# A change to a kernel

A Trainium2 kernel in Tile. Each change is traced through the code before it is run; then its result is given, and at the end why.

## The inputs

From the reference program:

~~~python
D_MODEL = 1024
BATCH = 1
SEQ = 512
DEPTH = 1
D_MIX = D_MODEL
DIFF_WIDTH = D_MIX // 2
DIFF_HEADS = 4
DIFF_QK_DIM = 64
DIFF_V_DIM = DIFF_WIDTH // DIFF_HEADS
NSA_WIDTH = D_MIX - DIFF_WIDTH
NSA_HEADS = 8
NSA_HEAD_DIM = NSA_WIDTH // NSA_HEADS
NSA_KV_HEADS = 2
NSA_GROUP = NSA_HEADS // NSA_KV_HEADS
CMP_BLOCK = 32
CMP_STRIDE = 16
CMP_HIDDEN = 256
SEL_BLOCK = 64
SEL_TOPK = 8
N_LOCAL_BLOCKS = 2
FORCE_BONUS = 1000.0
WINDOW = 512
Q_BLOCK = 128
SEL_Q_BLOCK = 32
RMS_EPS = 1e-6
NEG_BIG = -1e30
COL_DIFF_Q = DIFF_HEADS * 2 * DIFF_QK_DIM
COL_DIFF_K = DIFF_HEADS * 2 * DIFF_QK_DIM
COL_DIFF_V = DIFF_WIDTH
COL_DIFF_Z = DIFF_WIDTH
COL_NSA_Q = NSA_WIDTH
COL_NSA_KV = 6 * NSA_KV_HEADS * NSA_HEAD_DIM
COL_NSA_Z = NSA_WIDTH
COL_NSA_GATE = 3 * NSA_HEADS
IN_COLS = COL_DIFF_Q + COL_DIFF_K + COL_DIFF_V + COL_DIFF_Z + COL_NSA_Q + COL_NSA_KV + COL_NSA_Z + COL_NSA_GATE
D_CONV = 512
CONV_K = 3
N_HEADS = 8
HEAD_DIM = 64
D_ATTN = N_HEADS * HEAD_DIM
N_IDX_HEADS = 8
def setup_inputs(seed=0):
    out = dict(first_inputs(seed))
    for name, value in second_inputs(seed + 1).items():
        if name != "x":
            out[name + "_2"] = value
    return out
def setup_inputs(seed=0):
    import zlib
    import numpy as np
    out = dict(_drawn_inputs(seed))
    spreads = {}
    factors = {'norm_g': 2.673,
     'diff_q_norm_g': 4.71,
     'diff_k_norm_g': 5.756,
     'diff_lambda_q1': 34.09,
     'diff_lambda_k2': 3.112,
     'diff_subln_g': 4.824,
     'nsa_q_norm_g': 8.0,
     'nsa_k_norm_g': 8.0,
     'cmp_pos': 3.667,
     'cmp_b1': 8.0,
     'g_mix_2': 2.696,
     'b_gate_2': 8.0,
     'g_ffn_2': 11.792,
     'g_final_2': 7.745,
     'rel_bias_2': 3.434}
    for name, (base, spread) in spreads.items():
        noise = np.random.default_rng([zlib.crc32(name.encode()), seed]).standard_normal(out[name].shape)
        drawn = base * np.exp(spread * noise) if base else spread * noise
        out[name] = __import__('jax').numpy.asarray(drawn.astype(out[name].dtype))
    for name, factor in factors.items():
        out[name] = (out[name] * factor).astype(out[name].dtype)
    return out
~~~

## The kernel

This version passes the check below. Parts that the changes do not touch are left out, as marked.

~~~python
import contextlib
import heapq
import math
import concourse.bass as bass
import concourse.tile as tile
from concourse import mybir
from concourse.masks import make_identity
F32 = mybir.dt.float32
F32R = mybir.dt.float32r
AF = mybir.ActivationFunctionType
OP = mybir.AluOpType
AX = mybir.AxisListType.X
P = 128
T = 512
NT = 4
D = 1024
EPS = 1e-6
NEG = -1e30
TAKEN = -3e38
D_FF = 2816
# ... lines 21 to 27 stand in the diff
CMPAT = 1
ORDER = "dk0 dQ0 kvc dv0 nQ0:01 nkv0:01 dz nkv1 nz nQ1 dQ1 dk1 dv1"
POOL = {"s": 3, "d": 0, "n": 1, "i": 2, "t": 3, "b": 1, "f": 1}
WARM = 24
XP = 2
SPLITS = 3000
BOTH = 0
TAIL = {"d": 1, "n": 0, "b": 2, "c": 0}
BUFS = {"k8": 13, "k4": 13, "k2": 19, "kh": 4, "sm": 28}
def span(i):
    return (i + 1) * P
class Kernel:
    def __init__(self, tc, pool, psum, dram, h):
        self.tc = tc
        self.nc = tc.nc
        self.pool = pool
        self.psum = psum
        self.dram = dram
        self.h = h
        self.clock = 0.0
        self.pending = []
        self.tails = []
        self.serial = 0
        self.queue = []
        self.after = None
        self.busy = False
        self.done = set()
        self.units = []
        self.raws = {}
        self.parts = {}
        self.loaded = 0
        self.split = 0
        self.taken = 0
        self.phase = "s"
        self.credit = 0.0
        self.filling = False
    def t(self, cls, shape, dt=F32, name="w"):
        return self.pool.tile(shape, dt, name=name, tag=cls, bufs=BUFS[cls])
    def const(self, shape, name, dt=F32):
        return self.pool.tile(shape, dt, name=name, tag="c_" + name, bufs=1)
    def ps(self, shape, dt=F32, name="ps"):
        return self.psum.tile(shape, dt, name=name, tag="ps", bufs=8)
    def spend(self, ns):
        self.clock += ns
# ... lines 72 to 74 left out
        while self.pending and self.pending[0][0] <= self.clock:
# ... lines 76 to 80 left out
    def defer(self, ns, fn, tag=None):
        heapq.heappush(self.pending, (self.clock + ns, self.serial, tag, fn))
        self.serial += 1
    def flush(self, tag=None):
        was, self.busy = self.busy, True
        while True:
            due = [e for e in self.pending if tag is None or e[2] == tag]
            if not due:
                break
            e = min(due, key=lambda e: e[:2])
            self.pending.remove(e)
            heapq.heapify(self.pending)
            e[3]()
        self.busy = was
    def drain(self, tag=None):
        while any(tag is None or e[2] == tag for e in self.pending):
            if not self.step():
                self.advance()
    def dense(self, tag, gen):
        self.queue.append((tag, gen, self.after))
    def step(self):
        while self.queue:
            tag, gen, after = self.queue[0]
            if after is not None and after not in self.done:
                return False
            try:
                next(gen)
                return True
            except StopIteration:
                self.queue.pop(0)
                self.done.add(tag)
        return False
    def later(self, fn, keep):
        self.tails.append(fn)
        while len(self.tails) > keep:
            self.tails.pop(0)()
        return fn
    def settle(self, fn=None):
        while self.tails if fn is None else fn in self.tails:
            self.tails.pop(0)()
    def fill(self, ns):
        self.credit = min(self.credit + ns, ns + 1300)
        while self.credit > 0 and self.queue:
            self.filling = True
            went = self.step()
            self.filling = False
            if not went:
                break
    def ensure(self, *tags):
        for tag in tags:
            while tag not in self.done:
                assert self.step() or tag in self.done, tag
            self.drain(tag) if DRAIN else self.flush(tag)
# ... lines 134 to 140 left out
    def mm3(self, out, a, b, start, stop):
        (ah, al), (bh, bl) = a, b
        self.mm(out, ah, bh, start, False)
        self.mm(out, ah, bl, False, False)
        self.mm(out, al, bh, False, stop)
    def tr(self, out, in_, ident):
        self.nc.tensor.transpose(out, in_, ident)
        self.cost = getattr(self, "cost", 0.0) + (56.0 if in_.dtype == F32R else 109.0)
    def tick(self):
        c, self.cost = getattr(self, "cost", 0.0), 0.0
        if self.filling and not self.busy:
            self.credit -= c
        self.spend(c)
    def unit(self, srcs, nk, n, cls="k4", ns=5160.0):
        self.units.append((srcs, nk, n, cls, ns))
    def _load(self):
        srcs, nk, n, cls, _ = self.units[self.loaded]
        raw = self.t(cls, [P, nk, n], F32, "raw")
        for c0, ap in srcs:
            self.nc.sync.dma_start(raw[:, :, c0:c0 + ap.shape[-1]], ap)
        self.raws[self.loaded] = raw
        self.loaded += 1
    def _split(self):
        _, nk, n, cls, _ = self.units[self.split]
        raw = self.raws.pop(self.split)
        hi = self.t(cls, [P, nk, n], F32R, "whi")
        lo = self.t(cls, [P, nk, n], F32R, "wlo")
        self.nc.scalar.copy(hi, raw)
        every = POOL[self.phase]
        (self.nc.gpsimd if every and self.split % every == 0 else self.nc.vector).tensor_tensor(
            lo, raw, hi.bitcast(F32), op=OP.subtract)
        self.parts[self.split] = (hi, lo)
        self.split += 1
    def prefetch(self, ahead):
        while self.loaded < min(max(self.taken, self.split) + ahead, len(self.units)):
            self._load()
    def take(self):
        j = self.taken
        self.taken += 1
        self.prefetch(RAWS)
        while self.split < len(self.units) and (
                self.split <= j or sum(u[4] for u in self.units[j + 1:self.split]) < SPLITS):
            if self.split >= self.loaded:
                if self.split > j:
                    break
                self._load()
            self._split()
            self.prefetch(RAWS)
        return self.parts.pop(j)
def krows(w, k0, nk, c0, n):
    return w[k0 * P:(k0 + nk) * P, c0:c0 + n].rearrange("(k p) n -> p k n", p=P)
def parts_of(total, step):
    out, k = [], 0
    while k < total:
        out.append((k, min(step, total - k)))
        k += step
    return out
# ... lines 198 to 203 left out
def build(tc, pool, psum, dram, h):
    nc = tc.nc
    K = Kernel(tc, pool, psum, dram, h)
    t, ps, defer, tick = K.t, K.ps, K.defer, K.tick
    V, A, G = nc.vector, nc.scalar, nc.gpsimd
    x = h["x"][0]
    w_in, w_out = h["w_in"][0], h["w_out"][0]
    w_in2, w_out2 = h["w_in_2"][0], h["w_out_2"][0]
    wa, wb = h["w_branch_a_2"][0], h["w_branch_b_2"][0]
    wg, wu, wd = h["w_ffn_gate_2"][0], h["w_ffn_up_2"][0], h["w_ffn_down_2"][0]
    cw1 = h["cmp_w1"][0]
    out = h["out"][0]
    class Lazy(dict):
        def __missing__(self, name):
            self[name] = MAKE[name]()
            return self[name]
    S, MAKE = Lazy(), {}
    def copy(eng, o, i):
        if eng is A:
            A.copy(o, i)
        else:
            eng.tensor_copy(o, i)
    def sm(n=8, name="s"):
        return t("sm", [P, n], F32, name)
    def f32(ap):
# ... lines 229 to 241 stand in the diff
        def gen():
            banks = None
            for pi, (k0, nk) in enumerate(parts):
                wh, wl = K.take()
                if banks is None:
                    banks = [ps([P, per, n], name="acc") for _ in range(NT // per)]
                last = pi == len(parts) - 1
                for tt in range(NT):
                    a, bank = tt % per, banks[tt // per]
                    for k in range(nk):
                        K.mm3(bank[:, a, :], lhs(k0 + k, tt), (wh[:, k, :], wl[:, k, :]),
                              pi == 0 and k == 0 and a == 0, last and k == nk - 1)
                    if last and a == per - 1:
                        evac(tt - a, per, bank)
                    tick()
                    yield
                for piece in beside:
                    piece.step()
                    yield
        K.dense(tag, gen())
    def gen_i(tag, rhs, w, tiles, evac, nk=8, base=0):
        per = 8 // nk
        groups = [tiles[a:a + per] for a in range(0, len(tiles), per)]
        for grp in groups:
            c0 = base + grp[0] * P
            K.unit([(0, krows(w, 0, nk, c0, P * len(grp)))], nk, P * len(grp))
        def gen():
            for grp in groups:
                wh, wl = K.take()
                for gi, m in enumerate(grp):
                    o = ps([P, T], name="acc")
                    for k in range(nk):
                        a = (wh[:, k, gi * P:(gi + 1) * P], wl[:, k, gi * P:(gi + 1) * P])
                        K.mm3(o, a, rhs(k), k == 0, k == nk - 1)
                        if k % 2 and k < nk - 1:
                            tick()
                            yield
                    evac(m, o)
                    tick()
                    yield
        K.dense(tag, gen())
    def gen_tt(tag, lhs, w, nk, evac, per=1, cls="k4"):
        blocks = parts_of(nk, per)
        for k0, n in blocks:
            K.unit([(0, krows(w[0], w[1] + k0, n, 0, D))], n, D, cls)
        def gen():
            held = [K.take() for _ in blocks]
            for tt in range(NT):
                banks = [ps([P, T], name="acc") for _ in range(2)]
                for c in range(2):
                    s = slice(c * T, (c + 1) * T)
                    for (k0, n), (wh, wl) in zip(blocks, held):
                        for k in range(n):
                            K.mm3(banks[c], lhs(k0 + k, tt), (wh[:, k, s], wl[:, k, s]),
                                  k0 + k == 0, k0 + k == nk - 1)
                    tick()
                    yield
                evac(tt, banks)
                tick()
                yield
        K.dense(tag, gen())
    def rms_rows(halves, gB, both=False):
        ss, r = sm(2), sm(1)
        xn = [t("k2", [P, T], F32, "xn") for _ in range(2)]
        for c, a in enumerate(halves):
            junk = t("k2", [P, T], F32, "junk")
            A.activation(junk, a, AF.Square, scale=1.0 / 32.0, accum_out=ss[:, c:c + 1])
        if both:
            (G if both == 2 else V).tensor_tensor(xn[1], halves[1], gB[:, T:], op=OP.mult)
        G.tensor_scalar(r, ss[:, 0:1], ss[:, 1:2], EPS, op0=OP.add, op1=OP.add)
        G.tensor_tensor(r, r, mhalf, op=OP.pow)
        V.scalar_tensor_tensor(xn[0], halves[0], r, gB[:, :T], op0=OP.mult, op1=OP.mult)
        if both:
            A.activation(xn[1], xn[1], AF.Copy, scale=r)
        else:
            V.scalar_tensor_tensor(xn[1], halves[1], r, gB[:, T:], op0=OP.mult, op1=OP.mult)
        return xn
    def new_hT():
        return [[t("k8", [P, 4, T], F32R, "hT") for _ in range(2)] for _ in range(2)]
    def put_hT(xn, tt, hT):
        for b in range(2):
            pt = ps([P, 4, P], name="pt")
            for k in range(4):
                K.tr(pt[:, k, :], xn[b][:, k * P:(k + 1) * P], identF)
            s = slice(tt * P, (tt + 1) * P)
            A.copy(hT[0][b][:, :, s], pt)
            V.tensor_sub(hT[1][b][:, :, s], pt, f32(hT[0][b][:, :, s]))
        tick()
    def lhs_of(name):
        def f(k, tt):
            a = S[name]
            if K.pending:
                K.flush((name, tt))
            s = slice(tt * P, (tt + 1) * P)
            return a[0][k // 4][:, k % 4, s], a[1][k // 4][:, k % 4, s]
        return f
    def rhs_of(name):
        def f(k):
            a = S[name]
            for tt in range(NT if K.pending else 0):
                K.flush((name, tt))
            return a[0][k // 4][:, k % 4, :], a[1][k // 4][:, k % 4, :]
        return f
    xin = [t("k4", [P, D], F32, "xt") for _ in range(NT)]
    gB1 = t("k4", [P, D], F32, "gB")
    def x_load(tt):
        for c in range(XP):
            a = slice(c * D // XP, (c + 1) * D // XP)
# ... lines 350 to 355 left out
    identF = K.const([P, P], "identF")
    make_identity(nc, identF)
    warm = ps([P, P], name="warm")
    for _ in range(WARM):
# ... lines 360 to 393 left out
        for c, nm in enumerate(("q1", "k1", "q2", "k2")):
# ... lines 395 to 404 left out
        V.tensor_scalar(maskc, dist, 0.0, NEG, op0=OP.is_gt, op1=OP.mult)
# ... lines 406 to 408 left out
        V.tensor_scalar(cmask, cmask, 0.0, NEG, op0=OP.is_gt, op1=OP.mult)
        V.tensor_scalar(rowok, rowok, 31.0, None, op0=OP.is_ge)
        pv = ps([P, NV], name="pt")
# ... lines 412 to 439 left out
        A.activation(sq, view, AF.Square, scale=0.125)
# ... lines 441 to 446 left out
    def cls(n):
# ... lines 448 to 460 left out
    def heads_T(src, n, t0, put, wait, tag):
        def go():
            for a in range(n):
                for eng, dst, srcs in put(a):
                    pt = ps([P, len(srcs), P], F32R, name="pt")
# ... lines 466 to 469 left out
        defer(wait, go, tag)
    def q_evac(dst, qrow, extra=None):
        def evac(t0, n, bank):
# ... lines 473 to 486 left out
    def dk_evac(u):
        def evac(t0, n, bank):
            view = bank.rearrange("p a (c d) -> p (a c) d", d=64)
            r = head_rms(view, 8)
            R = t("k2", [P, 8, 64], F32, "R")
# ... lines 492 to 502 left out
    def dv_evac(u):
        def evac(t0, n, bank):
# ... lines 505 to 511 left out
        V.tensor_scalar(ex, ex, 1.0, None, op0=OP.add)
        V.reciprocal(gates[:, tt, :], ex)
    def softmax_rows(sc, bias, scale, n, z):
        p = t("k2", [P, T], F32, "p")
        nm = sm(1)
        V.tensor_tensor_reduce(out=p[:, :n], in0=sc[:, :n], in1=bias, scale=-scale, scalar=3e38,
                               op0=OP.add, op1=OP.min, accum_out=nm)
# ... lines 519 to 523 left out
    def probs_T(p, i, PT):
        pt = ps([P, i + 1, P], name="pt")
# ... lines 526 to 531 left out
        for src, (dh, dl) in pieces:
# ... lines 533 to 570 left out
    def diff_head(hd, fill):
        u, c0 = hd // 2, 2 * (hd % 2)
# ... lines 573 to 585 left out
                pr = ps([P, 4], name="pt")
# ... lines 587 to 595 left out
                    rb = ps([P, 4, P], name="pt")
# ... lines 597 to 640 left out
        for nm in ("dQ%d", "dKd%d", "dKl%d", "nQ%d", "nK%d"):
            MAKE[nm % u] = lambda: t("k8", [P, 4, T], F32R, "qk")
        MAKE["dV%d" % u] = lambda: t("k8", [P, 2, 4, 256], F32R, "dV")
    for nm in ("dz", "nz"):
        MAKE[nm] = lambda: t("k8", [P, 4, T], F32, "z")
    def z_evac(name, m0):
        def evac(m, o):
# ... lines 648 to 651 left out
    def nkv_evac(g):
        MAKE["nV%d" % g] = nv_make
        def evac(t0, n, bank):
            kv = bank.rearrange("p a (b v d) -> p (a b) v d", v=2, d=64)
            r = head_rms(kv[:, :, 0, :], 4)
            R = t("k2", [P, 2, 2, 64], F32, "R")
# ... lines 658 to 697 left out
    class Compress:
        def __init__(self, v):
            self.v, self.loaded, self.k0 = v, 0, 0
        def load(self):
            if self.loaded < 16:
                K.unit([(0, krows(cw1[self.v], self.loaded, 4, 0, 256))], 4, 256, ns=860.0)
                self.loaded += 4
        def step(self):
            k0, v = self.k0, self.v
            if k0 >= 16:
                return
            if k0 == 0:
                K.flush("cmp")
                self.bank = ps([P, 256], name="acc")
            wh, wl = K.take()
            At = S["At%d" % v]
            for k in range(4):
                a = At[:, k0 + k].rearrange("p l c -> p (l c)")
                K.mm(self.bank, a, wh[:, k, :], k0 + k == 0, False)
                K.mm(self.bank, a, wl[:, k, :], False, k0 + k == 15)
            self.k0 += 4
            if self.k0 == 16:
                H = t("k2", [P, 256], F32, "H")
                A.copy(H, self.bank)
                def go():
                    pt = ps([P, 2, P], name="pt")
                    hid = t("kh", [P, 2, 64], F32, "hid")
                    tmp = t("kh", [P, 2, 64], F32, "tmp")
                    for k in range(2):
                        K.tr(pt[:, k, :], H[:, k * P:(k + 1) * P], identF)
                    for k in range(2):
                        A.activation(tmp[:, k, :], pt[:, k, 0:64], AF.Identity,
                                     bias=vec[:, 29 + 2 * v + k:30 + 2 * v + k])
                    V.tensor_add(hid, pt[:, :, 64:P], tmp)
                    S["hid%d" % v] = hid
                    tick()
                    if v:
                        defer(LAG["hid"], cmp_finish, "hid")
                defer(LAG["hid"], go, "hid")
            tick()
# ... lines 738 to 741 left out
            pr = ps([64, 64], name="pt")
# ... lines 743 to 757 left out
                    pk = ps([P, 64], name="pt")
# ... lines 759 to 777 left out
    def cmp_attention(g):
        st = {}
        def rows(tt):
# ... lines 781 to 785 left out
            nm, z = sm(4), sm(4)
# ... lines 787 to 815 left out
    def nsa_pair(j, fill, beside=None):
        g = j // 2
        st = {}
        def finish(item):
# ... lines 820 to 825 left out
            def close():
                second = "og" in st
                if "rows%d" % g not in K.done or second and "nz" not in K.done:
                    return defer(1000, close, "nsa")
                K.flush("pc%d" % g)
                K.flush("vb")
                for c in range(2):
                    K.mm(o, S["VB"][:, hd, :], S["PC%d" % g][c], False, c == 1)
                tick()
                if not second:
                    st["og"] = t("k2", [P, T], F32, "og")
                og = st["og"]
                fold(og[64 * e:64 * e + 64], o)
                if second:
                    G.tensor_tensor(og, og, silu("nz")[:, j, :], op=OP.mult)
                    A.copy(S["oTn"][0][:, j, :], og)
                    V.tensor_sub(S["oTn"][1][:, j, :], og, f32(S["oTn"][0][:, j, :]))
# ... lines 843 to 896 left out
    def add_X(c0):
        def evac(t0, n, bank):
            xs = S["X"][c0 // T][:, t0:t0 + n, c0 % T:c0 % T + 256]
            V.tensor_tensor(xs, bank, xs, op=OP.add)
        return evac
    def add_rows(tt, banks):
        halves = []
        for c in range(2):
            xs = S["X"][c][:, tt, :]
            V.tensor_tensor(xs, banks[c], xs, op=OP.add)
            halves.append(xs)
        return halves
# ... lines 909 to 912 left out
    for nm in ("g_mix_2", "g_ffn_2", "g_final_2"):
        MAKE[nm] = lambda nm=nm: gain(nm)
    def next_norm(gname, tag, store=None):
        def evac(tt, banks):
            halves = add_rows(tt, banks)
            if store is not None:
                store(tt, halves)
            xn = rms_rows(halves, S[gname])
            defer(LAG["h"], lambda: put_hT(xn, tt, S[tag]), (tag, tt))
        return evac
    kv_cols = [[(2816 + 128 * b + 64 * g, 64) for b in range(4)] for g in range(2)]
    cmp = [Compress(v) for v in range(2)]
    makers = {
# ... lines 926 to 929 left out
        "dQ1": lambda **a: gen_ii("dQ1", hT1, w_in, [(256, 256)], 256, quads, q_evac("dQ1", 1), **a),
        "dk1": lambda **a: gen_ii("dk1", hT1, w_in, [(768, 256)], 256, quads, dk_evac(1), **a),
        "kvc": lambda **a: gen_i("kvc", hR1, w_in, [20, 21], cmp_evac),
        "dv1": lambda **a: gen_ii("dv1", hT1, w_in, [(1280, 256)], 256, quads, dv_evac(1), **a),
        "nkv0": lambda **a: gen_ii("nkv0", hT1, w_in, kv_cols[0], 256, quads, nkv_evac(0), **a),
        "nQ0": lambda **a: gen_ii("nQ0", hT1, w_in, [(2048, 256)], 256, quads, q_evac("nQ0", 2), **a),
        "nz": lambda **a: gen_i("nz", hR1, w_in, [26, 27, 28, 29], z_evac("nz", 26)),
        "nkv1": lambda **a: gen_ii("nkv1", hT1, w_in, kv_cols[1], 256, quads, nkv_evac(1), **a),
        "nQ1": lambda **a: gen_ii("nQ1", hT1, w_in, [(2304, 256)], 256, quads, q_evac("nQ1", 3), **a),
    }
    for nm in ORDER.split():
        nm, _, b = nm.partition(":")
        makers[nm](**({"beside": [cmp[int(v)] for v in b]} if b else {}))
# ... lines 943 to 945 left out
    K.after, nm, k0 = ends[early]
    for c0 in range(0, D, 256):
        gen_ii("%s%d" % (nm, c0), pair_lhs(nm), w_out, [(c0, 256)], 256, [(0, 4)], add_X(c0), wr=k0)
    K.after, nm, k0 = ends[final]
    gen_tt("wo", pair_lhs(nm), (w_out, k0), 4, next_norm("g_mix_2", "h2", X_store))
    MAKE["h2"] = new_hT
    h2l, h2r = lhs_of("h2"), rhs_of("h2")
    iws = K.const([P, NT, 8], "iws")
    for u in range(2):
        for nm in ("iQ%d", "bQ%d"):
            MAKE[nm % u] = lambda: t("k8", [P, 4, T], F32R, "qk")
    for nm in ("iK", "bK"):
        MAKE[nm] = lambda: t("k4", [P, 2, T], F32R, "bK")
    def bv_make():
        return t("k2", [P, 4, P], F32R, "bV")
    MAKE["bV"] = bv_make
    def i_evac(u):
        def evac(tt, n, bank):
            qs = pair_split(bank[:, 0, 0:256].rearrange("p (c d) -> p c d", d=64), 4)
            heads_T(None, 1, tt, lambda a: [(A, S["iQ%d" % u], [qs[:, c] for c in range(4)])], LAG["i"], "idx")
            if u == 0:
                kh, kl = dup_split(bank[:, :, 256:320], 1)
                heads_T(None, 1, tt, lambda a: [(V, S["iK"], [kh[:, 0], kl[:, 0]])], LAG["i"], "idx")
            else:
                A.activation(iws[:, tt, :], bank[:, 0, 256:264], AF.Copy, scale=8 ** -0.5 * 64 ** -0.5)
        return evac
    def bq_evac(u):
        def evac(tt, n, bank):
            src = bank[:, 0, 0:256].rearrange("p (c d) -> p c d", d=64)
            qs = t("k2", [P, 4, 2, 64], F32R, "qs")
            A.activation(qs[:, :, 0, :], src, AF.Copy, scale=0.125)
            V.scalar_tensor_tensor(qs[:, :, 1, :], src, 0.125, f32(qs[:, :, 0, :]), op0=OP.mult, op1=OP.subtract)
            heads_T(None, 1, tt, lambda a: [(A, S["bQ%d" % u], [qs[:, c] for c in range(4)])], LAG["i"], "bq")
            if u == 0:
                kh, kl = dup_split(bank[:, :, 256:320], 1)
                heads_T(None, 1, tt, lambda a: [(V, S["bK"], [kh[:, 0], kl[:, 0]])], LAG["i"], "bq")
            else:
                v = S["bV"]
                A.copy(v[:, tt, 0:64], bank[:, 0, 256:320])
                V.tensor_sub(v[:, tt, 64:P], bank[:, 0, 256:320], f32(v[:, tt, 0:64]))
        return evac
    MAKE["yc"] = lambda: [t("k8", [P, 4, T], F32R, "yc") for _ in range(2)]
    for c in range(4):
        MAKE["sg%d" % c] = lambda: t("k8", [P, 4, T], F32, "sg")
    def conv_evac(m, o):
        kind, c = m // 4, m % 4
        if kind == 1:
            S["cc"] = t("k2", [P, T], F32, "cc")
            A.copy(S["cc"], o)
        elif kind == 2:
            u = t("k2", [P, T], F32, "cu")
            V.tensor_tensor(u, o, S["cc"], op=OP.mult)
            y = t("k2", [P, T], F32, "cy")
            w = [vec[:, 16 + 4 * k + c:17 + 4 * k + c] for k in range(3)]
            A.activation(y, u, AF.Copy, scale=w[2])
            V.scalar_tensor_tensor(y[:, 1:], u[:, :T - 1], w[1], y[:, 1:], op0=OP.mult, op1=OP.add)
            V.scalar_tensor_tensor(y[:, 2:], u[:, :T - 2], w[0], y[:, 2:], op0=OP.mult, op1=OP.add)
            S["cy"] = y
        else:
            y = S["cy"]
            V.tensor_tensor(y, o, y, op=OP.mult)
            yh, yl = [a[:, c, :] for a in S["yc"]]
            A.copy(yh, y)
            V.tensor_sub(yl, y, f32(yh))
    def gate_evac(m, o):
        sg = S["sg%d" % (m // 4)][:, m % 4, :]
        if m < 8:
            S["sig"] = A.activation(sg, o, AF.Sigmoid, bias=vec[:, m:m + 1]).ins
        else:
            A.copy(sg, o)
    def ya_evac(m, o):
        sg = S["sg%d" % (m // 4)][:, m % 4, :]
        V.tensor_tensor(sg, o, sg, op=OP.mult)
    MAKE["m"] = lambda: [[t("k8", [P, 4, T], F32R, "mg") for _ in range(2)] for _ in range(2)]
    def yb_evac(m, o):
        mg = t("k2", [P, T], F32, "mg1")
        V.tensor_tensor(mg, o, S["sg%d" % (2 + m // 4)][:, m % 4, :], op=OP.mult)
        G.tensor_tensor(mg, mg, S["sg%d" % (m // 4)][:, m % 4, :], op=OP.add)
        mh, ml = [a[m // 4][:, m % 4, :] for a in S["m"]]
        A.copy(mh, mg)
        V.tensor_sub(ml, mg, f32(mh))
    def rhs4(name):
        def f(k):
            return S[name][0][:, k, :], S[name][1][:, k, :]
        return f
    K.after = None
    gen_ii("idx0", h2l, w_in2, [(2176, 256), (2688, 64)], 320, thirds, i_evac(0), packed=False)
    gen_ii("idx1", h2l, w_in2, [(2432, 256), (2752, 8)], 264, thirds, i_evac(1), packed=False)
    gen_ii("bq0", h2l, w_in2, [(1536, 256), (2048, 64)], 320, thirds, bq_evac(0), packed=False)
    gen_ii("bq1", h2l, w_in2, [(1792, 256), (2112, 64)], 320, thirds, bq_evac(1), packed=False)
    gen_i("conv", h2r, w_in2, [4, 8, 0, 5, 9, 1, 6, 10, 2, 7, 11, 3], conv_evac)
    gen_i("ga", h2r, w_in2, list(range(8)), gate_evac, base=2760)
    gen_i("ya", rhs4("yc"), wa, list(range(8)), ya_evac, nk=4)
    gen_i("gb", h2r, w_in2, list(range(8, 16)), gate_evac, base=2760)
    K.after = "dsa"
    MAKE["at"] = lambda: [t("k8", [P, 4, T], F32R, "at") for _ in range(2)]
    gen_i("yb", rhs4("at"), wb, list(range(8)), yb_evac, nk=4)
# ... lines 1043 to 1115 stand in the diff
    x_load(3)
    K.prefetch(3)
    for tt in range(NT):
        halves = [xin[tt][:, 0:T], xin[tt][:, T:D]]
        xn = rms_rows(halves, gB1, BOTH)
        if tt == 0:
            K._split()
        put_hT(xn, tt, S["hT"])
        if tt:
            K.step()
    constants()
    K.ensure("dQ0", "dk0")
    def compressed(g):
        if g == 0:
            K.ensure(*[b.split(":")[0] for b in ORDER.split() if ":" in b])
            K.drain("hid")
            K.drain("kc")
        rows = cmp_attention(g)
        for tt in range(NT):
            rows(tt)
            K.fill(FILL["c%d" % g])
        K.done.add("rows%d" % g)
# ... lines 1138 to 1140 left out
    for job in jobs:
        kind, c = job[0], int(job[1])
        K.ensure(*needs.get(job, ()))
        K.phase = kind
# ... lines 1145 to 1150 left out
        elif left == []:
            left = None
            K.ensure(early + "z")
            if early == "d":
                K.ensure("dv1")
            K.flush(ends[early][0])
            K.done.add(ends[early][0])
    K.drain()
    K.done.add(ends[final][0])
    K.ensure("wo")
    def index_scores(i, fill):
        n = span(i)
        acc = t("k2", [P, T], F32, "acc")
        for hd in range(8):
            sc = scores(S["iQ%d" % (hd // 4)][:, hd % 4, i * P:(i + 1) * P], S["iK"][:, 0], S["iK"][:, 1], n)
            r = t("k2", [P, T], F32, "r")
            A.activation(r[:, :n], sc, AF.Relu)
            V.scalar_tensor_tensor(acc[:, :n], r[:, :n], iws[:, i, hd:hd + 1],
                                   maskc[:, T - n:] if hd == 0 else acc[:, :n], op0=OP.mult, op1=OP.add)
            tick()
            K.fill(fill)
        return acc
    def top_mask(i, acc, fill):
        n = span(i)
        for _ in range(16):
            m8 = sm(8)
            V.max(m8, acc[:, :n])
            V.match_replace(acc[:, :n], m8, acc[:, :n], TAKEN)
            K.fill(fill)
        V.tensor_scalar(S["M"][:, i - 1, :n], acc[:, :n], TAKEN, NEG, op0=OP.not_equal, op1=OP.mult)
    MAKE["M"] = lambda: t("k8", [P, 3, T], F32, "M")
    dsa_steps = [(hd, i) for hd in range(8) for i in range(NT)]
    bias = {}
    def dsa_bias(k):
# ... lines 1185 to 1188 left out
        if i == 0:
            S["tb"] = t("k2", [P, T], F32, "tb")
            nc.sync.dma_start(S["tb"], bass.AP(tensor=rel_all.tensor, offset=rel_all.offset + hd * P * 640 + 127,
                                               ap=[[639, P], [1, T]]))
        bias[k] = t("k2", [P, T], F32, "bm")
        G.tensor_tensor(bias[k][:, :n], S["tb"][:, T - n:],
                        maskc[:, T - n:] if i == 0 else S["M"][:, i - 1, :n], op=OP.add)
    def dsa_head(hd, fill):
        st = {}
        def finish():
            e = hd % 2
            o = ps([P, T], name="o")
            pv_pair(o, st["PT"], lambda kt: S["bV"][:, kt, :], True, True)
            if e == 0:
                S["ob"] = t("k2", [P, T], F32, "ob")
            fold(S["ob"][64 * e:64 * e + 64], o)
            if e:
                S["last"] = A.copy(S["at"][0][:, hd // 2, :], S["ob"]).ins
                V.tensor_sub(S["at"][1][:, hd // 2, :], S["ob"], f32(S["at"][0][:, hd // 2, :]))
        for i in range(NT):
            n = span(i)
            enter()
            k = NT * hd + i
# ... lines 1212 to 1214 left out
            with tc.issue_after(S["sig"]):
                p = softmax_rows(sc, bias.pop(k)[:, :n], 1.0, n, z)
            def tail(z=z, p=p, n=n):
                V.reciprocal(z, z)
                G.tensor_scalar(p[:, :n], p[:, :n], z, 1.0, op0=OP.mult, op1=OP.mult)
            K.later(tail, TAIL["b"])
            def go(i=i, p=p, tail=tail):
# ... lines 1222 to 1226 left out
                if i == NT - 1:
                    defer(LAG2, finish)
            defer(LAG1, go)
            tick()
            K.fill(fill)
    K.phase = "i"
    K.ensure("idx0", "idx1")
    relative_rows()
    for i in range(1, NT):
        S["acc%d" % i] = index_scores(i, FILL["i"])
    K.ensure("bq0", "bq1")
    K.phase = "t"
    for i in range(1, NT):
        top_mask(i, S.pop("acc%d" % i), FILL["t"])
    K.ensure("ga", "ya")
    K.phase = "b"
    for k in range(AHEAD):
        dsa_bias(k)
    for hd in range(8):
        dsa_head(hd, FILL["b"])
    K.drain()
    K.ensure("gb")
    with tc.issue_after(S["last"]):
        for m in range(8, 16):
            sg = S["sg%d" % (m // 4)][:, m % 4, :]
# ... lines 1252 to 1257 stand in the diff
    "diff_lambda_k2", "diff_subln_g", "nsa_q_norm_g", "nsa_k_norm_g", "cmp_pos", "cmp_w1", "cmp_b1", "cmp_w2",
    "w_out", "g_mix_2", "w_in_2", "b_gate_2", "conv_w_2", "w_branch_a_2", "w_branch_b_2", "w_out_2", "rel_bias_2",
    "g_ffn_2", "w_ffn_gate_2", "w_ffn_up_2", "w_ffn_down_2", "g_final_2",
]
def emit(tc, h, stage="all"):
    with tc.tile_pool(name="sb", bufs=1) as pool, \
            tc.tile_pool(name="ps", bufs=1, space=bass.MemoryType.PSUM) as psum, \
            tc.tile_pool(name="dr", bufs=1, space=bass.MemoryType.DRAM) as dram, \
            contextlib.nullcontext():
        build(tc, pool, psum, dram, h)
def kernel(**inputs):
    import numpy as np
    import concourse.bacc as bacc
    from concourse.bass_utils import run_bass_kernel_spmd
    nc = bacc.Bacc("TRN2", target_bir_lowering=False, num_devices=1)
    arrays, h = {}, {}
    for name in NAMES:
        a = np.ascontiguousarray(inputs[name])
        arrays["in_" + name] = a
        h[name] = nc.dram_tensor("in_" + name, a.shape, mybir.dt.from_np(a.dtype), kind="ExternalInput").ap()
    h["out"] = nc.dram_tensor("out_0", (1, T, D), F32, kind="ExternalOutput").ap()
# ... lines 1279 to 1282 left out
~~~

## The check

Each version is built for the chip and then run in the instruction-level simulator with its race detector on. The run must end, and the outputs must be finite and agree with the reference within bounds. A version can fail by a data race, a semaphore race, a deadlock, NaN or inf, wrong values, a read of memory that it has not written, or a refusal by the build. The simulator fills memory that was never written with NaN and refuses most reads of bytes that still belong to an earlier tile. Tile gives a tile its slot at its first write; tiles of one tag take their slots in the order in which the code first writes them, while other ready work may be reordered; a deadlock over slots is found when the kernel is built.

## Change 1, to the kernel above

~~~diff
--- before.py
+++ after.py
@@ -21,7 +21,7 @@
 LAG1, LAG2, DEPTH, AHEAD = 12000, 4000, 8, 2
 LAG = {"hid": 6000, "qr": 7500, "kr": 4000, "q": 6000, "k": 11000, "nk": 9500, "i": 6500, "h": 8000, "pc": 7500, "od": 4000, "or": 3000}
 FILL = {"b": 900, "c0": 1200, "c1": 2800, "d0": 2000, "d1": 2000, "d2": 500, "d3": 100, "i": 1100, "n0": 1000, "n1": 600, "n2": 1000, "n3": 5100, "t": 1900}
-HALVES = 2
+WAHEAD, LOADS, DNS = 3, 6, 4000.0
 RAWS = 2
 SEQ = "d0 d1 n0 n1 n2 d2 d3 n3"
 DRAIN = True
@@ -229,13 +229,13 @@
         return ap.bitcast(F32)
     def bcast(ap, n):
         return bass.AP(tensor=ap.tensor, offset=ap.offset, ap=[[0, P]] + list(ap.ap))
-    def gen_ii(tag, lhs, w, cols, n, parts, evac, packed=True, wr=None, beside=()):
+    def gen_ii(tag, lhs, w, cols, n, parts, evac, packed=True, wr=None, beside=(), cls="k4", ns=5160.0):
         for k0, nk in parts:
             srcs, c = [], 0
             for c0, m in cols:
                 srcs.append((c, krows(w, (wr or 0) + k0, nk, c0, m)))
                 c += m
-            K.unit(srcs, nk, n)
+            K.unit(srcs, nk, n, cls, ns)
             for piece in beside:
                 piece.load()
         per = 2 if packed else 1
@@ -1043,73 +1043,168 @@
     for c0 in range(0, D, 256):
         gen_ii("wo2%d" % c0, lhs_of("m"), w_out2, [(c0, 256)], 256, [(0, 4)], add_X(c0))
     m_lhs = lhs_of("m")
-    gen_tt("wo2", lambda k, tt: m_lhs(k + 4, tt), (w_out2, 4), 4, next_norm("g_ffn_2", "h3"))
-    MAKE["h3"] = new_hT
+    gen_tt("wo2", lambda k, tt: m_lhs(k + 4, tt), (w_out2, 4), 4, lambda tt, banks: rows_evac(tt, banks))
     K.after = None
-    h3r = rhs_of("h3")
+    doubles = list(range(11))
     chunks = [(0, 2)] + [(f, 4) for f in range(2, 22, 4)]
     def final_evac(tt, banks):
         halves = add_rows(tt, banks)
         o = rms_rows(halves, S["g_final_2"], True)
         for c in range(2):
             nc.sync.dma_start(out[tt * P:(tt + 1) * P, c * T:(c + 1) * T], o[c])
-    def gen_gu(tag, f0, nf):
-        for f in range(f0, f0 + nf):
-            for w in (wg, wu):
-                K.unit([(0, krows(w, 0, 8, f * P, P))], 8, P)
-        def close(f, banks, act):
-            sg = t("k2", [P, T], F32, "sl")
-            A.activation(sg, banks[0], AF.Silu)
-            V.tensor_tensor(sg, banks[1], sg, op=OP.mult)
-            A.copy(act[0][:, f, :], sg)
-            V.tensor_sub(act[1][:, f, :], sg, f32(act[0][:, f, :]))
-        def first(banks, ws):
-            for c in range(2):
-                s = slice(c * 256, (c + 1) * 256)
-                for o, (wh, wl) in zip(banks, ws):
-                    for k in range(8):
-                        h = [a[k // 4][:, k % 4, s] for a in S["h3"]]
-                        K.mm3(o[:, s], (wh[:, k, :], wl[:, k, :]), h, k == 0 and c == 0, k == 7)
-                        if k == 3:
-                            tick()
-                            yield
-                if c == 0:
-                    for tt in range(NT):
-                        K.flush(("h3", tt))
-        def gen():
-            act = [t("k8", [P, 4, T], F32R, "act") for _ in range(2)]
-            S["act%d" % f0] = act
-            start = 0
-            if f0 == 0:
-                start = HALVES
-                ws = [K.take() for _ in range(2 * start)]
-                banks = [ps([P, T], name="acc") for _ in ws]
-                for tt in range(2):
-                    K.flush(("h3", tt))
-                yield from first(banks, ws)
-                for f in range(start):
-                    close(f, banks[2 * f:2 * f + 2], act)
-            for f in range(start, nf):
-                banks = []
-                for _ in range(2):
-                    wh, wl = K.take()
-                    o = ps([P, T], name="acc")
-                    banks.append(o)
-                    for k in range(8):
-                        K.mm3(o, (wh[:, k, :], wl[:, k, :]), h3r(k), k == 0, k == 7)
-                        if k % 2:
-                            tick()
-                            yield
-                close(f, banks, act)
-        K.dense(tag, gen())
+    def act_make():
+        return [t("k8", [P, 4, T], F32R, "act") for _ in range(2)]
     for f0, nf in chunks:
-        gen_gu("gu%d" % f0, f0, nf)
+        MAKE["act%d" % f0] = act_make
         lhs = pair_lhs("act%d" % f0)
         if f0 + nf < 22:
             for c0 in range(0, D, 256):
-                gen_ii("dn%d_%d" % (f0, c0), lhs, wd, [(c0, 256)], 256, [(0, nf)], add_X(c0), wr=f0)
+                gen_ii("dn%d_%d" % (f0, c0), lhs, wd, [(c0, 256)], 256, parts_of(nf, 2), add_X(c0), wr=f0,
+                       cls="k2", ns=DNS)
         else:
             gen_tt("dn", lhs, (wd, f0), nf, final_evac)
+    def split_of(src, eng, name):
+        hi, lo = t("k4", [P, 4, 256], F32R, name + "h"), t("k4", [P, 4, 256], F32R, name + "l")
+        A.copy(hi, src)
+        eng.tensor_tensor(lo, src, f32(hi), op=OP.subtract)
+        return hi, lo
+    class Pair:
+        def __init__(self, d):
+            self.d, self.w, self.b, self.raw = d, {}, {}, None
+            self.prepared = 0
+        def load(self):
+            if self.raw is None:
+                self.raw = {}
+                for nm, w, k0 in (("11", wg, 0), ("21", wg, 4), ("12", wu, 0), ("22", wu, 4)):
+                    r = self.raw[nm] = t("k4", [P, 4, 256], F32, "raw")
+                    nc.sync.dma_start(r, krows(w, k0, 4, self.d * 256, 256))
+        def prepare(self, upto):
+            steps = ("1", "2", "6", "5", "7", "4", "3")
+            self.load()
+            R = self.raw
+            while self.prepared <= upto and self.prepared < 7:
+                n = steps[self.prepared]
+                if n == "1":
+                    src = R["11"]
+                elif n == "2":
+                    src = R["21"]
+                elif n == "6":
+                    self.t1, self.t2 = [t("k4", [P, 4, 256], F32, "sum") for _ in range(2)]
+                    V.tensor_tensor(self.t1, R["12"], R["11"], op=OP.subtract)
+                    V.tensor_tensor(self.t2, R["22"], self.t1, op=OP.subtract)
+                    src = self.t2
+                elif n == "5":
+                    src = self.t1
+                elif n == "7":
+                    V.tensor_tensor(R["12"], R["12"], R["22"], op=OP.subtract)
+                    src = R["12"]
+                elif n == "4":
+                    V.tensor_tensor(R["21"], R["21"], self.t2, op=OP.subtract)
+                    src = R["21"]
+                else:
+                    src = R["22"]
+                self.w[n] = split_of(src, V, "w")
+                self.prepared += 1
+        def product(self, n, bank, first):
+            wh, wl = self.w.pop(n)
+            a = S["hA" + {"1": "11", "2": "12", "3": "S4", "4": "22", "5": "S1", "6": "S2", "7": "S3"}[n]]
+            for f in range(2):
+                for k in range(4):
+                    s = slice(f * P, (f + 1) * P)
+                    K.mm3(bank[:, f, :], (wh[:, k, s], wl[:, k, s]), (a[:, 0, k, :], a[:, 1, k, :]),
+                          first and f == 0 and k == 0, True)
+            tick()
+        def keep(self, bank):
+            s = t("k2", [P, 2, 256], F32, "part")
+            A.copy(s, bank)
+            return s
+        def add(self, bank, part):
+            s = t("k2", [P, 2, 256], F32, "gu")
+            V.tensor_tensor(s, bank, part, op=OP.add)
+            return s
+        def close(self, c, gate, up):
+            f0 = next(a for a, n in chunks if a <= 2 * self.d < a + n)
+            act, r = S["act%d" % f0], 2 * self.d - f0
+            sg = gate if c == 0 else t("k2", [P, 2, 256], F32, "sl")
+            A.activation(sg, gate, AF.Silu)
+            V.tensor_tensor(sg, up, sg, op=OP.mult)
+            hi, lo = [a[:, r:r + 2, c * 256:(c + 1) * 256] for a in act]
+            A.copy(hi, sg)
+            V.tensor_sub(lo, sg, f32(hi))
+        def step(self, n):
+            b = self.b
+            if n in "125":
+                b[n] = ps([P, 2, 256], name="acc")
+                self.product(n, b[n], True)
+            if n == "1":
+                self.p1 = self.keep(b["1"])
+            elif n == "2":
+                self.gate0 = self.add(b["2"], self.p1)
+            elif n == "6":
+                self.product(n, b["1"], False)
+                self.u2 = self.keep(b["1"])
+            elif n == "7":
+                self.product(n, b["1"], False)
+                u3 = self.keep(b["1"])
+                self.up1 = self.add(b["5"], u3)
+            elif n == "4":
+                self.product(n, b["1"], False)
+                self.close(1, b["1"], self.up1)
+            elif n == "3":
+                self.product(n, b["5"], False)
+                self.close(0, self.gate0, self.add(b["5"], self.u2))
+    for nm in ("11", "12", "22", "S1", "S2", "S3", "S4"):
+        MAKE["hA" + nm] = lambda: t("k8", [P, 2, 4, 256], F32R, "hA")
+    rows3 = {}
+    def put_hA(tt):
+        xn, c = rows3[tt], tt % 2
+        if tt < 2:
+            blocks = [("11", xn[0]), ("12", xn[1])]
+        else:
+            x0 = rows3[c]
+            s = [t("k2", [P, T], F32, "xs") for _ in range(4)]
+            V.tensor_tensor(s[0], xn[0], xn[1], op=OP.add)
+            V.tensor_tensor(s[1], s[0], x0[0], op=OP.subtract)
+            V.tensor_tensor(s[2], xn[0], x0[0], op=OP.subtract)
+            V.tensor_tensor(s[3], x0[1], s[1], op=OP.subtract)
+            blocks = [("S2", s[1]), ("S1", s[0]), ("S3", s[2]), ("22", xn[1]), ("S4", s[3])]
+        for nm, src in blocks:
+            pt = ps([P, 4, P], name="pt")
+            for k in range(4):
+                K.tr(pt[:, k, :], src[:, k * P:(k + 1) * P], identF)
+            hi, lo = [S["hA" + nm][:, a, :, c * P:(c + 1) * P] for a in range(2)]
+            A.copy(hi, pt)
+            V.tensor_sub(lo, pt, f32(hi))
+            tick()
+    def rows_evac(tt, banks):
+        rows3[tt] = rms_rows(add_rows(tt, banks), S["g_ffn_2"])
+        defer(LAG["h"], lambda: put_hA(tt), ("h3", tt))
+    def feed_forward():
+        pairs = [Pair(d) for d in doubles]
+        plan = [(0, "1"), (0, "2"), (1, "1"), (1, "2"), (0, "6"), (0, "5"), (0, "7"), (1, "6"), (0, "4"), (0, "3"),
+                (1, "5"), (1, "7"), (2, "1"), (1, "4"), (1, "3")]
+        for d in doubles[2:]:
+            plan += [(d, n) for n in "2657"] + ([(d + 1, "1")] if d + 1 < 11 else []) + [(d, "4"), (d, "3")]
+        need = [(d, "1265743".index(n)) for d, n in plan]
+        start, lead = plan.index((0, "3")) + 1, plan.index((2, "3")) + 1
+        due = [0.0] * start + [16.0 * (j + 1 - start) / (lead - start) for j in range(start, lead)]
+        due += [16.0 + 16.0 * (j + 1 - lead) / 7 for j in range(lead, len(plan))]
+        pairs[0].load()
+        for tt in range(2):
+            K.flush(("h3", tt))
+        went = 0
+        for j, (d, n) in enumerate(plan):
+            for a in range(j, min(j + WAHEAD, len(plan))):
+                pairs[need[a][0]].prepare(need[a][1])
+            for a in range(j, min(j + LOADS, len(plan))):
+                pairs[plan[a][0]].load()
+            if n not in "12":
+                for tt in range(2, NT):
+                    K.flush(("h3", tt))
+            pairs[d].step(n)
+            while went < int(due[j] + 1e-6) and K.queue[0][0] != "dn":
+                assert K.step()
+                went += 1
     K.prefetch(1)
     x_load(2)
     K.prefetch(2)
@@ -1252,6 +1347,8 @@
             A.activation(sg, sg, AF.Sigmoid, bias=vec[:, m:m + 1])
     K.done.add("dsa")
     K.phase = "f"
+    K.ensure("wo2")
+    feed_forward()
     K.ensure("dn")
 NAMES = [
     "x", "norm_g", "w_in", "diff_q_norm_g", "diff_k_norm_g", "diff_lambda_q1", "diff_lambda_k1", "diff_lambda_q2",
~~~

### Trace

1. The hunks, in order.
 - Constants: `HALVES` becomes `WAHEAD, LOADS, DNS = 3, 6, 4000.0`.
 - `gen_ii` gains `cls` and `ns`, both passed to `K.unit`.
 - `wo2`'s evacuation becomes `rows_evac`, and `h3` (four k8 tiles) is replaced by seven `hA..` k8 tiles.
 - `gen_gu` is removed, with its queue entries "gu0", "gu2" and so on. `act_make` enters `MAKE` for each chunk.
 - The down units become `[P, 2, 256]` in tag k2.
 - New code: `split_of`, `Pair` (k4 raws, sums and splits, PSUM banks "1", "2", "5"), `put_hA`, `rows_evac`, `feed_forward`.
 - At the end: `K.ensure("wo2")`, then `feed_forward()`, then `K.ensure("dn")`.

2. Shapes and tags. `hA` `[P,2,4,256]` fp32 is 2048 x 4 = 8 KiB, the same as `[P,4,T]` in k8. `[P,4,256]` is 4 KiB in k4, as `[P,D]` is. `[P,2,256]` is 2 KiB in k2 and exactly one PSUM bank. No tag grows.

3. The algebra. Are the seven products combined correctly?
 - Token halves are the rows of A and feature halves its columns. The gate is B's first block column, the up matrix its second.
 - Weights: `t1 = R12 - R11`, `t2 = R22 - t1`, product 7 uses `R12 - R22`, product 4 uses `R21 - t2`.
 - Activations: `s[0]` = A21+A22, `s[1] = s[0]` - A11, `s[2]` = A21 - A11, `s[3]` = A12 - `s[1]`.
 - Product 7 carries both signs flipped, so it is unchanged. Product 4 carries a minus, as the second gate half needs.
 - Gate half 0 = P1+P2. Bank "1" holds P1, then P1+P6 (`u2`), then +P7 (`u3`), then -P4, which is gate half 1. `up1` = P5+`u3`. Up half 0 = P5+P3+`u2`.
 All four outputs are right.

4. PSUM bits in `product`. `first and f == 0 and k == 0` gives one start per bank. For `f == 1, k == 0` the columns' bits are clear, so that matmul overwrites. Products 6, 7 and 4 then add to bank "1" where the bits are set. The Trainium skill's PSUM page states that `last_mm` has no effect on hardware and that a synchronised read in the middle of a group is allowed. `keep` reads the bank through Tile, which orders it. This closes.

5. Engines. The PSUM readers are `A` and `V`. No VectorE instruction takes two PSUM inputs: in `add`, `bank` is PSUM and `part` is SBUF; in `close`, for c = 0 `up` is SBUF, and for c = 1 `up1` is SBUF. No GpSimd instruction touches PSUM here.

6. k4 slots, 13 of them. At j = 0 there are raws for pairs 0 and 1 (8), splits (0,"1") and (0,"2") (4), and split (1,"1") (2): 14. Does the last one block for ever? The slots of (0,"1") are freed by product (0,"1"), which needs only those splits and `hA11`. At j = 2, `t2` waits on product (1,"1"), which likewise needs nothing later. No cycle shows in the opening trips.

7. k8 slots. If the residual holds two tiles (its maker is left out), then with `m` four and `hA` seven, 13 are used. `m` leaves after wo2, and the remaining room holds two `act` pairs. `act6` is first written at (3,"4"), and dn0 has 16 yields.
 - `start` = 10, and `lead` lies just after (2,"3"), where `due` is 16.
 - So `feed_forward`'s pacing alone finishes dn0 before (3,"4"), and dn2's 32 yields finish after (4,"3"), before `act10`.
 This closes, provided the queue stands at dn0's beginning when `feed_forward` starts.

8. Does it stand there? `K.ensure("wo2")` runs `while tag not in self.done: assert self.step() or tag in self.done`. In `step`, a generator's end is handled by `except StopIteration: self.queue.pop(0); self.done.add(tag)`, with no return. The `while self.queue` loop goes on to the next entry.
 - `wo2`'s generator ends only on the `next` after its last `yield`: three yields per tt, 12 in all, then StopIteration on the 13th call.
 - The same `step` call then takes the next entry. `gen_gu` is gone, so that entry is "dn0_0".
 - Its `after` comes from `K.after = None`, set just after `wo2` is queued, so the test `after is not None and after not in self.done` does not hold it back.

9. The first trip of dn0_0 therefore runs inside `K.ensure("wo2")`.
 - `wh, wl = K.take()` takes its k2 unit, and a bank pair is created.
 - For tt = 0 and k = 0, 1 it emits `K.mm3(bank[:, a, :], lhs(k0 + k, tt), ...)`, with `lhs = pair_lhs("act0")`. That is the stationary operand of matmuls over act0's rows 0 and 1, high and low.
 - Then `tick(); yield`, and `step` returns True.

10. Who writes `act0` before that? Under this name only `Pair.close` writes it, through `A.copy(hi, sg)` and `V.tensor_sub(lo, ...)`. `Pair` objects are made in `feed_forward`, called on the next line. The earliest close is `(0, "4")`, at plan index 8. Before the change, "gu0" stood between wo2 and dn0_0 and wrote act0; that entry is removed and nothing replaces it.

11. Could the left-out `pair_lhs` rescue it? Even if it flushed pending work, pending then holds at most the `("h3", tt)` entries, which write `hA` and not `act0`. No printed route puts a Pair into pending before `feed_forward`. `act_make` only calls `pool.tile`, which writes nothing. The earlier `K.ensure("gb")` has the same run-on, but its next entry, `yb`, is held by `after = "dsa"`. No such hold exists for dn0_0.

12. Consequence. The matmuls of dn0_0 for tt = 0 precede any write of act0 in program order, so Tile's dependencies make the later writes follow these reads, not precede them. The tile has had no first write and owns no valid contents. If some address is used, the bytes are an earlier k8 tile's or unwritten.

13. Other places. The pacing is now one step ahead: `went` = 16 reaches dn2's first step right after (2,"3"), when act2's pairs 1 and 2 are complete, so that is harmless. At the end `went` is 141 of 144, and `K.ensure("dn")` finishes the rest.

14. Weighing. The algebra, shapes, bits and opening slot counts hold. The read of `act0` ahead of its only writer is certain on every schedule, since program order itself is wrong. The forecast is a refusal as a read of memory never written or still another tile's. NaN or a build error over the unwritten tile are the less likely forms.

Verdict before the run: it reads memory that it has not written, or goes out of bounds (chance of passing: 5 in 100).

### Result

The version read memory that it had not written, or went out of bounds.

~~~text
RuntimeError: Attempt to read data for sbuf tensor act_8553 (id: 1347) accessed memory that's potentially conflicting with
  - mg_7943 (line 65, 
~~~

## Trying a fix

Steps 8 to 12 found it: `act_8553` (id 1347) is `act0`, read by "dn0_0" during `K.ensure("wo2")`. Its bytes conflict with `mg_7943`, from `m`; line 65 is the return in `t`. The message is cut there. The down entries need a hold until `feed_forward`.

~~~diff
--- before.py
+++ after.py
@@ -1045,5 +1045,5 @@
     m_lhs = lhs_of("m")
     gen_tt("wo2", lambda k, tt: m_lhs(k + 4, tt), (w_out2, 4), 4, lambda tt, banks: rows_evac(tt, banks))
-    K.after = None
+    K.after = "pairs"
     doubles = list(range(11))
     chunks = [(0, 2)] + [(f, 4) for f in range(2, 22, 4)]
@@ -1193,4 +1193,5 @@
         for tt in range(2):
             K.flush(("h3", tt))
+        K.done.add("pairs")
         went = 0
         for j, (d, n) in enumerate(plan):
~~~

When wo2 ends, `step` now finds "dn0_0" held and returns False, while the tag is done, so the assertion holds. `due` then starts the down work after `(0, "3")`, and each chunk's first read follows its last pair. The k4, k8 and k2 counts appear to fit. What remains is a fault the early stop hid, in the reused PSUM banks or in the left-out `pair_lhs`. Chance of passing: 85 in 100.

The patched version passed the check.

The pass confirms that holding every down entry, "dn" included, behind "pairs" ends the early read; it was not run on a chip. The patch cures the fault, and no down work that could rightly have started is held back. Both hunks ran together only. `K.done.add("pairs")` runs before the first pair is emitted, so the hold only stops the run-on out of "wo2". From there on every chunk, the first included, is ordered behind its pairs by the count in `due` alone. A change to the plan or to `due` would have to keep that order, or add a hold per chunk.

## Why change 1 failed

The deciding rule comes from the code: on a generator's end, `step` runs `self.queue.pop(0); self.done.add(tag)` and loops on to the next entry in the same call, so only an `after` that is not yet done keeps that entry from starting. Before the change the "gu0" entry stood next in the queue and wrote `act0` ahead of the down products. A chip would be harmed too: the emitted program multiplies bytes that are not `act0`'s yet, and no later step recomputes that product.

The trace in hindsight. Steps 8 to 10 decided it and hold: the missing return in `step`, the absent hold on "dn0_0", and `act0`'s writer coming later. Step 6 has one wait wrong: at j = 2, `t2` need not wait on product (1,"1"), because the write of `t1` just before it is the last reader of `R["11"]`, whose slot, with the four of (0,"1") and (0,"2"), is enough for the 18th tile; its conclusion stands. Step 1 leaves out that the last chunk's down units stay `[P, 1, D]` in k4. Recounted: `lead` is 22, the plan has 77 entries, `went` ends at int(141.71) = 141, and 16 + 4 x 32 = 144 down yields come before "dn". The lead of one step in step 13 belongs to the failing version; in the patched version `dn2` starts with the 17th step, after (2,"3"). Step 7 rests on a stated guess about the residual's left-out maker, and step 11 on the left-out `pair_lhs`. The result settles the doubt in step 11, since nothing there wrote `act0` first, and the choice in step 14, a refused read of another tile's bytes.

To carry over. When a change takes a producer out of a work queue and emits it from straight-line code instead, check what the queue's step does on finishing an entry: whether it runs on into a consumer that the removed entry used to precede.
